# A change to a kernel

A Trainium2 kernel in raw Bass. Each change is traced through the code before it is run; then its result is given, and at the end why.

## The inputs

From the reference program:

~~~python
D_MODEL = 1024
BATCH = 1
SEQ = 256
DEPTH = 2
DEC_BATCH = 1
DEC_SEQ = 512
PAST_LEN = 128
GRID_W = 64
N_MIXERS = 2
N_RET_LAYERS = (DEPTH + 1) // 2
N_NA_LAYERS = DEPTH // 2
RET_HEADS = 4
RET_QK_DIM = D_MODEL // RET_HEADS
RET_V_DIM = 2 * D_MODEL // RET_HEADS
RET_CHUNK = 128
ROPE_THETA = 10000.0
NA_HEADS = 16
NA_HEAD_DIM = D_MODEL // NA_HEADS
NA_MAX_ROWS = 8
NA_WIN_COLS = 16
NA_Q_COLS = 16
NA_BAND_COLS = 32
N_EXPERTS = 16
EC_CAPACITY = 2
D_FF_EXPERT = D_MODEL
PLE_DIM = 256
NORM_EPS = 1e-6
kernel_name = "hybrid_retention_natten_ec_encoder"
F32 = jnp.float32
_drawn_inputs = setup_inputs
def setup_inputs(seed: int = 0) -> dict:
    key = jax.random.key(seed)
    ks = jax.random.split(key, 24)
    def nrm(k, shape, scale):
        return jax.random.normal(k, shape, F32) * scale
    def gain(k, shape):
        return 1.0 + 0.05 * jax.random.normal(k, shape, F32)
    D = D_MODEL
    base_logit = jnp.asarray(np.log(2.0 ** (5 + np.arange(RET_HEADS)) - 1.0), F32)
    return {
        "x_prompt": nrm(ks[0], (BATCH, SEQ, D), 1.0),
        "x_sample": nrm(ks[1], (DEC_BATCH, DEC_SEQ, D), 1.0),
        "p_prompt": nrm(ks[2], (DEPTH, BATCH, SEQ, PLE_DIM), 1.0),
        "p_sample": nrm(ks[3], (DEPTH, DEC_BATCH, DEC_SEQ, PLE_DIM), 1.0),
        "ret_w_in": nrm(ks[4], (N_RET_LAYERS, D, 6 * D), D ** -0.5),
        "ret_decay_logit": base_logit[None, None, :] + nrm(ks[5], (N_RET_LAYERS, 2, RET_HEADS), 0.1),
        "ret_gn_w": gain(ks[6], (N_RET_LAYERS, 2 * D)),
        "ret_w_out": nrm(ks[7], (N_RET_LAYERS, 2 * D, D), (2 * D) ** -0.5),
        "na_w_in": nrm(ks[8], (N_NA_LAYERS, D, 3 * D), D ** -0.5),
        "na_rpb": nrm(ks[9], (N_NA_LAYERS, NA_HEADS, 2 * NA_MAX_ROWS - 1, 2 * NA_WIN_COLS - 1), 0.1),
        "na_w_out": nrm(ks[10], (N_NA_LAYERS, D, D), D ** -0.5),
        "mix_norm": gain(ks[11], (DEPTH, D)),
        "ffn_norm": gain(ks[12], (DEPTH, D)),
        "ple_norm": gain(ks[13], (DEPTH, D)),
        "router_w": nrm(ks[14], (DEPTH, D, N_EXPERTS), D ** -0.5),
        "exp_w_gate": nrm(ks[15], (DEPTH, N_EXPERTS, D, D_FF_EXPERT), D ** -0.5),
        "exp_w_up": nrm(ks[16], (DEPTH, N_EXPERTS, D, D_FF_EXPERT), D ** -0.5),
        "exp_w_down": nrm(ks[17], (DEPTH, N_EXPERTS, D_FF_EXPERT, D), D_FF_EXPERT ** -0.5),
        "ple_w_up": nrm(ks[18], (DEPTH, PLE_DIM, D), PLE_DIM ** -0.5),
        "ple_w_gate": nrm(ks[19], (DEPTH, D, D), D ** -0.5),
        "final_norm": gain(ks[20], (D,)),
    }
def setup_inputs(seed=0):
    import zlib
    import numpy as np
    out = dict(_drawn_inputs(seed))
    spreads = {}
    factors = {'na_rpb': 3.38, 'ple_norm': 3.877}
    for name, (base, spread) in spreads.items():
        noise = np.random.default_rng([zlib.crc32(name.encode()), seed]).standard_normal(out[name].shape)
        drawn = base * np.exp(spread * noise) if base else spread * noise
        out[name] = __import__('jax').numpy.asarray(drawn.astype(out[name].dtype))
    for name, factor in factors.items():
        out[name] = (out[name] * factor).astype(out[name].dtype)
    return out
~~~

## The kernel

This version passes the check below. Parts that the changes do not touch are left out, as marked.

~~~python
from contextlib import ExitStack
import numpy as np
import concourse.bass as bass
from concourse import mybir
ALU = mybir.AluOpType
ACT = mybir.ActivationFunctionType
AX_X = mybir.AxisListType.X
F32 = mybir.dt.float32
F32R = mybir.dt.float32r
BF16 = mybir.dt.bfloat16
U32 = mybir.dt.uint32
P = 128
D = 1024
DT = D // P
SEQ_P, SEQ_S = 256, 512
TOK = SEQ_P + SEQ_S
TT = TOK // P
GROUPS = [(0, SEQ_P), (SEQ_P, SEQ_S)]
HALF = 512
# ... lines 20 to 24 left out
STRIP = SEQ_S + SEQ_S - P
STRIP0 = SEQ_S - P
GRID_W = 64
NA_HEADS, NA_DH = 16, 64
QUAD = 4
QUADS = NA_HEADS // QUAD
ROWS_P, ROWS_S = SEQ_P // GRID_W, SEQ_S // GRID_W
COLS_P, COLS_S = P // ROWS_P, P // ROWS_S
# ... lines 33 to 35 left out
WIDE_S, WIDE_P = 3 * COLS_S, 3 * COLS_P
A_P = 2 * ROWS_P - 1
A0_P = RPB_A // 2 - (ROWS_P - 1)
EXPERTS = 16
CAP_P, CAP_S = 2 * SEQ_P // EXPERTS, 2 * SEQ_S // EXPERTS
CAP = CAP_P + CAP_S
PLE = 256
MASKED = -1e30
# ... lines 44 to 49 stand in the diff
    return base + i * per if per else base
class Plan:
    def __init__(self, n):
        self.count = [0] * n
        self.where = {}
    def add(self, phase, keys, passes=1):
        places = [place for _, place in keys]
        local = {}
        for key, place in keys:
# ... lines 59 to 66 left out
class Chain:
    def __init__(self, eng, sem):
        self.eng, self.sem, self.base, self.local, self.i, self.per = eng, sem, 0, 0, 0, 0
    def link(self, ins):
        ins.then_inc(self.sem, 1)
        self.local += 1
        self.eng.wait_ge(self.sem, at(self.base + self.local, self.per, self.i))
# ... lines 74 to 99 left out
        nt = unit(u)[4]
# ... lines 101 to 143 left out
def na_pieces(u, more):
    out = []
    for c, (steps, before) in enumerate(NA_SPLITS):
        for k, step in enumerate(steps):
# ... lines 148 to 158 left out
    before = NA_DENSE.get(u - 1)
    ready = before[0] if before and before[1][-1] == 1 and (more or before[0][0][0] != "n") else None
    return part(u), part(u - 2), part(u - 4) if u % 2 == 0 else None, part(u - 4), dense, ready
def na_keys(more):
# ... lines 163 to 176 left out
    for k in keys:
# ... lines 178 to 180 left out
        banks = place.get(kind, [6, 7])
        out.append((k, banks[n % len(banks)]))
    return out
# ... lines 184 to 190 stand in the diff
            return ctx.enter_context(nc.sbuf_tensor(name, shape, dt))
        def sem(name):
            return ctx.enter_context(nc.semaphore(name))
# ... lines 194 to 196 left out
        bias_p = nc.dram_tensor("bias_p", [COLS_P, NA_HEADS, A_P, WIDE_P], F32, kind="Internal").ap()
        KB = 1024
        arena = nc.sbuf_base + (-nc.sbuf_base) % 64
        sb("arena", [P, (arena - nc.sbuf_base + 200 * KB) // 4])
        def put(name, shape, at_kb, dt=F32):
            return nc.alloc_sbuf_tensor_at(name, shape, dt, offset=arena + int(at_kb * KB))
# ... lines 203 to 206 left out
        w_parts = [put(f"w_parts{k}", [P, 2, 2048], kb, F32R) for k, kb in enumerate((96, 112, 128, 160))]
        resid = put("resid", [P, TT, D], 144)
        xn = put("xn", [P, 2, D], 168)
        xn_first = [put(f"xn_first{t}", [P, D], kb) for t, kb in enumerate((64, 68, 72, 76, 60, 84))]
        xn_mid = [put(f"xn_mid{t}", [P, D], kb) for t, kb in enumerate((176, 180, 60, 84, 168, 192))]
        xn_late = [put(f"xn_late{t}", [P, D], kb) for t, kb in enumerate((168, 172, 66, 70, 74, 78))]
# ... lines 213 to 217 left out
        r_qk_low = [[put(f"r_qk_low{g}{j}", [P, 2, GROUPS[g][1]], 184 + (2, 8)[g] * j, F32R) for j in range(2)]
# ... lines 219 to 221 left out
        r_qk_full = [[put(f"r_qk_full{g}{j}", [P, 2, GROUPS[g][1]], 184 + (2, 8)[g] * j) for j in range(2)]
# ... lines 223 to 230 left out
        r_og = [put(f"r_og{t}", [P, 512], kb) for t, kb in enumerate((184, 186, 192, 194))]
        r_gn = put("r_gn", [P, 2 * D], 168)
        m_x = put("m_x", [CAP, D], 144)
        m_silu = put("m_silu", [CAP, 2, HALF], 148)
        m_hid = put("m_hid", [CAP, D], 152)
        m_y = put("m_y", [CAP, D], 156)
# ... lines 237 to 244 stand in the diff
        e_p = put("e_p", [P, TT, PLE], 44)
        e_us = put("e_us", [P, TT, D], 50)
        e_sig = put("e_sig", [P, 2, HALF], 90)
        n_qk = [put(f"n_qk{k}", [P, 4, TOK], kb, F32R) for k, kb in enumerate((48, 188))]
# ... lines 249 to 254 left out
        n_w = [put(f"n_w{f}", [P, 2, 2048], kb, F32R) for f, kb in enumerate((48, 176))]
        ident = sb("ident", [P, P])
        ident16 = sb("ident16", [P, P], BF16)
        mask = sb("mask", [P, MASK_W], BF16)
        rw_parts = [sb(f"rw_parts{k}", [P, 2, DT, EXPERTS], F32R) for k in range(2)]
        sumsq = sb("sumsq", [P, 8])
        meansq = sb("meansq", [P, 8])
        rstd = sb("rstd", [P, 8])
        minus_half = sb("minus_half", [P, 8])
        lg = sb("lg", [P, 2 * RET_HEADS])
# ... lines 265 to 273 stand in the diff
        idx_out = sb("idx_out", [CAP, 1], U32)
        rsm = sb("rsm", [P, 4, 8])
        mx = sb("mx", [P, 2])
        nmx = sb("nmx", [P, 2])
        den = sb("den", [P, 2, QUAD])
        rden = sb("rden", [P, QUAD])
        bank = [ctx.enter_context(nc.psum_tensor(f"bank{b}", [P, HALF], F32)) for b in range(8)]
# ... lines 281 to 283 left out
        def plan_moe(l):
            psum.add(f"route{l}", ([((k, t, c), (2 * t + c) % 4) for k, t, c in norm_keys(1, (0, 1))] if l == 0 else []) +
                     [(("lg", 0), 4), (("lt", 0), 5), (("aff", 0), 4), ("gate", 6), ("idx", 7)])
            psum.add(f"rows{l}", moe_x)
            psum.add(f"first{l}", moe_gu + moe_x)
            psum.add(f"moe{l}", moe_gu + moe_h + moe_x + moe_y, EXPERTS - 2)
            psum.add(f"last{l}", moe_gu + moe_h + moe_y)
            psum.add(f"down{l}", [("h0", 4), ("h1", 5)] + moe_y)
        def plan_ple(l):
            keys = [(("u", t, f), (2 * t + f) % 4) for t in range(TT) for f in range(2)]
            keys += [(("T2", t, c), 4 + c) for t in range(2) for c in range(2)]
            for t in range(TT):
                keys += [(("g", t, f), (2 * t + k) % 4) for k, f in enumerate(halves(t))]
# ... lines 297 to 300 left out
            psum.add(f"ple{l}", keys)
        def plan_inputs(l):
            psum.add(f"inputs{l}", [(("pt", j), j) for j in range(TT // 2)])
        def halves(t):
            return (0, 1) if t < TT - 1 else (1, 0)
        psum.add("ret", psum_keys(ret_keys()))
# ... lines 307 to 309 left out
        psum.add("na0", [(k, 6 + n % 2) for n, k in enumerate(NA_NEXT)])
        psum.add("tail3", [(("T3", TT - 1, c), 4 + c) for c in range(2)])
        psum.add("na", na_keys(True), QUADS - 1)
# ... lines 313 to 337 left out
        def plan_chunks(phase, kind, passes=1):
            raw_loads.add(phase, [((c, k), buffer_of(phase, c)) for c, (n, _) in enumerate(chunks[kind]) for k in range(n)],
                          passes)
            splits_n.add(phase, [((c, k), 0) for c in range(len(chunks[kind])) for k in range(pieces_of(phase))], passes)
            if phase == "ret":
                goes_on.add(phase, [(c, 0) for c, (_, end) in enumerate(chunks[kind]) if end is None], passes)
# ... lines 344 to 358 left out
        ret_th, ple_th, na_th = sem("ret_th"), [sem(f"ple_th{l}") for l in range(2)], sem("na_th")
        na_tl = sem("na_tl")
        dve_step, pool_step = sem("dve_step"), sem("pool_step")
# ... lines 362 to 367 stand in the diff
        norm_sq = [sem(f"norm_sq{n}") for n in range(7)]
        norm_rs = [sem(f"norm_rs{n}") for n in range(7)]
        norm_rows = [sem(f"norm_rows{n}") for n in range(7)]
# ... lines 371 to 375 left out
        ret_rot, ret_qk_high, ret_qk_low = sem("ret_rot"), sem("ret_qk_high"), sem("ret_qk_low")
        ret_v_high, ret_s_high, ret_s_low = sem("ret_v_high"), sem("ret_s_high"), sem("ret_s_low")
        ret_var, ret_rstd, ret_og = sem("ret_var"), sem("ret_rstd"), sem("ret_og")
# ... lines 379 to 385 stand in the diff
        moe_wl = [sem(f"moe_wl{l}") for l in range(2)]
        moe_wused = [sem(f"moe_wused{l}") for l in range(2)]
        moe_th = [sem(f"moe_th{l}") for l in range(2)]
# ... lines 389 to 399 left out
        def fill(pe, phase, key, i=0):
            b, first, per, _ = psum.get(phase, key, i)
            if first > 1 or per:
                pe.wait_ge(bank_free[b], at(first - 1, per, i))
            return bank[b], bank_full[b]
        def filled(eng, phase, key, i=0):
# ... lines 406 to 408 left out
        def matmuls_done(eng, phase, key, i=0):
            b, _, _, n = psum.get(phase, key, i)
            eng.wait_ge(bank_full[b], n)
        def drained(eng, phase, key, i=0):
# ... lines 413 to 445 left out
        def high_of_chunk(act, phase, c, i=0, dst=None, pieces=None):
            n_dmas = chunks[phase.rstrip("01") if phase[0] in "pr" else phase][c][0]
            b, first, per, _ = raw_loads.get(phase, (c, n_dmas - 1), 0)
            for k in pieces or range(pieces_of(phase)):
                if k == 0:
                    act.wait_ge(raw_full[b], at(16 * first, 16 * per, i))
                cols = piece(phase, k)
                nc.scalar.copy((d_parts[:, b, 0, :] if dst is None else dst)[:, cols], raw[:, b, cols]).then_inc(part_h, 1)
        def low_of_chunk(dve, phase, c, i=0, dst=None, pieces=None):
            b = buffer_of(phase, c)
            high, low = (d_parts[:, b, 0, :], d_parts[:, b, 1, :]) if dst is None else dst
            for k in pieces or range(pieces_of(phase)):
                cols = piece(phase, k)
# ... lines 459 to 473 left out
        def tile_rows(src, t, order):
            if not order:
                return [(src[t * P:(t + 1) * P, :], resid[:, t, :])]
            rows, cols, first, k = (ROWS_P, COLS_P, 0, t) if t < 2 else (ROWS_S, COLS_S, SEQ_P, t - 2)
# ... lines 478 to 501 left out
        def _(sp):
# ... lines 503 to 505 left out
            sp.dma_start(gain[:, 0, :], mix_norm[0:1, :].broadcast_to([P, D])).then_inc(first_gain_in, 16)
            def block_of(w, t0, nt, first, n):
                return w.rearrange("(t p) f -> p t f", p=P)[:, bass.ds(t0, nt), bass.ds(first, n)]
            def chunk(phase, c, *srcs):
                b = buffer_of(phase, c)
                nt, n = srcs[0].shape[1], srcs[0].shape[2]
                dst = raw[:, b, 0:nt * n * len(srcs)].rearrange("p (t f) -> p t f", t=nt)
                for k, src in enumerate(srcs):
                    sp.dma_start(dst[:, :, k * n:(k + 1) * n], src).then_inc(raw_full[b], 16)
# ... lines 515 to 523 left out
            def shifted(first, n_a, wide):
                v = na_rpb_padded[first:first + 64]
                return bass.AP(tensor=v.tensor, offset=v.offset,
                               ap=[[RPB_A * RPB_B, NA_HEADS], [RPB_B, n_a], [1, wide]])
# ... lines 528 to 534 left out
            for c in range(len(RET_CHUNKS)):
                if c >= 16:
                    bias_rows(c - 16)
                if c == 2:
                    sp.dma_start(cos_t[:], rope_cos).then_inc(const_in, 16)
                    sp.dma_start(sin_t[:], rope_sin).then_inc(const_in, 16)
                    sp.dma_start(r_diff[:, :], row_minus_col).then_inc(const_in, 16)
                if c == 3:
# ... lines 543 to 548 stand in the diff
                    raw_free(sp, "ret", c - 2)
                chunk("ret", c, *ret_chunk(c))
            def moe_loads(l, *before):
                def load(c, n, place=None):
                    place = c if place is None else place
                    w = (exp_w_gate, exp_w_up, exp_w_down)[c // 4]
                    dst = wt[:, place // 2, place % 2 * 2048:place % 2 * 2048 + 2048].rearrange("p (t f) -> p t f", t=2)
                    sp.dma_start(dst, block_of(w[l, n], 2 * (c % 4), 2, 0, D)).then_inc(slot_full[place], 16)
# ... lines 557 to 638 left out
        def _(pool):
            chain = Chain(pool, pool_step)
# ... lines 641 to 663 left out
            def stored_group(l, g):
# ... lines 665 to 667 left out
                if l:
                    rows, cols = ((ROWS_P, COLS_P), (ROWS_S, COLS_S))[g]
# ... lines 670 to 681 left out
            def mixture(l, order):
                rows_stored(pool, l)
                drained(pool, f"route{l}", "idx")
                def gather(e):
                    if isinstance(e, int):
                        rows = idx_t[:, e:e + 1]
                    else:
                        chain.link(nc.gpsimd.tensor_copy(idx_in[:], idx_t[:, bass.ds(e, 1)]))
                        hold(pool)
                        rows = idx_in[:, :]
                    nc.gpsimd.indirect_dma_start(
                        out=m_x[:, :], out_offset=None, in_=rows_normed[l],
                        in_offset=bass.IndirectOffsetOnAxis(ap=rows, axis=0)).then_inc(moe_rows[l], 16)
                def scatter(phase, i, n, rows=m_y):
# ... lines 696 to 701 left out
                    nc.gpsimd.indirect_dma_start(
                        out=rows_summed[l], out_offset=bass.IndirectOffsetOnAxis(ap=idx_out[:, :], axis=0),
                        in_=rows[:, :], in_offset=None, compute_op=ALU.add).then_inc(moe_added[l], 16)
# ... lines 705 to 709 left out
                for part in (*m_xt, *m_hidt):
                    nc.gpsimd.memset(part[:, :, CAP:P].bitcast(F32), 0.0).then_inc(moe_pad[l], 1)
# ... lines 712 to 725 left out
                rows = natural_rows if l else column_rows
# ... lines 727 to 730 left out
            def load_bias(q, g):
                rows, cols, table, w, lo = ((ROWS_P, COLS_P, bias_p, WIDE_P, 8 * WIDE_S),
                                            (ROWS_S, COLS_S, bias_s, WIDE_S, 0))[g]
                for r in range(rows):
                    a = rows - 1 - r
                    src = table[:, bass.ds(q * QUAD, QUAD), a:a + rows, :].rearrange("c h a w -> c h (a w)")
                    pool.dma_start(bias[r * cols:(r + 1) * cols, :, lo:lo + rows * w], src).then_inc(na_bias[g], 16)
            for t in range(TT):
                root(0, t)
            pool.dma_start(r_gn[:, :], ret_gn_w.broadcast_to([P, 2 * D])).then_inc(gn_in, 16)
# ... lines 741 to 773 left out
        def _(act):
# ... lines 775 to 792 left out
            def high_columns(n, t, phase, kind):
                for c in range(2):
                    b, _ = filled(act, phase, (kind, t, c))
                    nc.scalar.copy(xt[0][:, 4 * c:4 * c + 4, t * P:(t + 1) * P],
# ... lines 797 to 805 left out
                high_of_chunk(act, "ret", c)
            def strip_exp(u):
                act.wait_ge(strip_arg, UNITS[u][0] + 1)
# ... lines 809 to 815 stand in the diff
                nc.scalar.activation(x, x, ACT.Exp).then_inc(moe_exp[l], 1)
            def queries_high(u):
                g, n = unit(u)[1], unit(u)[3]
                for j in range(2):
                    act.wait_ge(ret_rot, 2 * u + j + 1)
                    nc.scalar.copy(r_qk[:, 2 * j:2 * j + 2, 0:n], r_qk_full[g][j][:, :, :])\
                        .then_inc(ret_qk_high, 1)
            def scores_high(u):
                n, nt = unit(u)[3:]
                for t in range(nt):
                    drained(act, "ret", ("s", u, t))
                    nc.scalar.copy(r_s[0][:, t, 0:n], r_s_full[:, t, 0:n]).then_inc(ret_s_high, 1)
# ... lines 828 to 833 left out
            for u in range(len(UNITS)):
                nt = unit(u)[4]
                def transposed(t):
                    b, _ = filled(act, "ret", ("tr", u, t))
                    nc.scalar.copy(r_ot[0][:, :, t * P:(t + 1) * P],
# ... lines 839 to 847 left out
                if u == 1:
                    act.wait_ge(late_in, 2 * 16)
                    nc.scalar.copy(rw_parts[0][:], rw[:]).then_inc(rw_h, 1)
# ... lines 851 to 859 left out
                for t in range(nt):
                    b, _ = filled(act, "ret", ("v", u, t))
                    nc.scalar.copy(r_v[0][:, t, :], b[:, :]).then_inc(ret_v_high, 1)
# ... lines 863 to 889 left out
            def mixture(l, order):
                def high(phase, key, i, dst, c):
                    b, _ = filled(act, phase, key, i)
                    nc.scalar.copy(dst[:, 4 * c:4 * c + 4, 0:CAP],
                                   b[:, 0:4 * CAP].rearrange("p (f n) -> p f n", f=4)).then_inc(moe_th[l], 1)
# ... lines 895 to 905 left out
                def expert(phase, i, n):
                    more = phase in ("first", "moe")
                    up = (lambda k: k) if phase == "first" else (lambda k: (i, k)) if phase == "moe" else (lambda k: n + k - 1)
                    def silu(f):
                        b, done = filled(act, f"{phase}{l}", f"g{f}", i)
                        nc.scalar.activation(m_silu[:, f, :], b[0:CAP, :], ACT.Silu).then_inc(done, 1)
# ... lines 912 to 983 left out
            def embedding(l):
                n, phase = 3 * l + 2, f"ple{l}"
                def up(a, z):
                    for k in range(a, z):
                        t, f = k // 2, k % 2
                        b, done = filled(act, phase, ("u", t, f))
                        nc.scalar.copy(e_us[:, t, f * HALF:(f + 1) * HALF], b[:, :]).then_inc(done, 1)
                def gate(t, k):
# ... lines 992 to 1030 left out
            def product_out(phase, key, q, i=0):
                kind, k = key
                a, w = (0, SEQ_P) if kind[0] == "n" else (SEQ_P, SEQ_S)
                if kind[-1] == "k":
# ... lines 1035 to 1037 left out
                    else:
                        nc.scalar.copy(n_qk[0][:, k, a:a + w], b[:, 0:w]).then_inc(na_high, 1)
                elif kind[-1] == "v" and k % 2 == 0:
                    b, done = filled(act, phase, key, i)
                    nc.scalar.copy(n_v[:, k, :], b[:, 0:256]).then_inc(done, 1)
# ... lines 1043 to 1050 left out
            def attended(t):
                drained(act, "nal", ("o", t))
                nc.scalar.copy(xt[0][:, :, t * P:(t + 1) * P], n_ot[:, :, t * P:(t + 1) * P]).then_inc(na_th, 1)
            def attention(phase, q, i):
                n = len(na_units())
                for u in range(NA_STEPS):
# ... lines 1057 to 1059 left out
                    if trans and u % 2 == 0:
                        w = NA_KEYS[trans[0]][1] * P
                        b, done = filled(act, phase, ("pt", u - 2), i)
                        nc.scalar.copy(n_pt[:, 0, 0:w], b[:, 0:w]).then_inc(done, 1)
# ... lines 1064 to 1108 left out
        def _(pe):
            def transposes(phase, key, srcs, i=0, w=P):
                b, full = fill(pe, phase, key, i)
                for c, src in enumerate(srcs):
                    k = src.shape[0]
                    last = nc.tensor.transpose(b[:, c * w:(c + 1) * w], src, ident[0:k, 0:k])
                last.then_inc(full, 1)
            def keep_busy(phase, key, n):
                b, _ = fill(pe, phase, key)
                for _ in range(n):
                    nc.tensor.transpose(b[:, 0:P], ident[:, :], ident[:, :])
# ... lines 1120 to 1129 left out
            def logits(l, g):
                columns_ready(1 + 3 * l, GROUP_TILES[g])
                first, n = GROUPS[g]
                part_products([rw_parts[k][:, l, :, :] for k in range(2)], lambda k, m, j: xt[k][:, j, first:first + n],
                              route_phase(l, g), [("lg", g)], DT, lambda m: slice(0, EXPERTS), True, True, m=EXPERTS)
            def logit_tiles(l, g):
# ... lines 1136 to 1149 stand in the diff
                    if first:
                        b, full = fill(pe, phase, key, i)
                    else:
                        b, full = bank[psum.get(phase, key, i)[0]], bank_full[psum.get(phase, key, i)[0]]
                    for j in range(tiles):
                        for wk, xk in ((0, 0), (1, 0), (0, 1)):
# ... lines 1156 to 1158 left out
                            ins = nc.tensor.matmul(b[0:m, 0:rhs.shape[-1]], lhs, rhs,
                                                   start=(first and j == 0 and wk == xk == 0),
                                                   stop=(last and j == tiles - 1 and xk == 1))
                    if last:
                        ins.then_inc(full, 1)
                if not last and done is not None:
                    ins.then_inc(done, 1)
            def chunk_parts(phase, c, i=0, tiles=4, wide=HALF, dst=None):
                pe.wait_ge(part_l, splits_n.get(phase, (c, pieces_of(phase) - 1), i)[3])
                both = (d_parts[:, buffer_of(phase, c), :, :] if dst is None else dst[:, :, :])[:, :, 0:tiles * wide]
# ... lines 1169 to 1176 left out
            def queries_keys(u, between=None):
                _, _, first, n, _ = unit(u)
                two_chunks("qk", u, [("qk", u, f) for f in range(4)], lambda k, a, j: xt[k][:, j, first:first + n],
                           lambda f: slice(f * P, (f + 1) * P), between)
# ... lines 1181 to 1236 left out
                                      [("out", u, t, f)], 4, None, True, True)
            def mixture(l):
                logits(l, 0)
# ... lines 1240 to 1249 stand in the diff
                        transposes(phase, f"x{c}", [m_x[:, (4 * c + k) * P:(4 * c + k + 1) * P] for k in range(4)],
                                   e, CAP)
                def product_of_parts(phase, key, lhs, i, between=None):
                    both = [fill(pe, f"{phase}{l}", f"{key}{f}", i) for f in range(2)]
                    for k in range(4):
# ... lines 1255 to 1257 left out
                        for f, (b, full) in enumerate(both):
# ... lines 1259 to 1264 left out
                            if k == 3:
                                last.then_inc(full, 1)
# ... lines 1267 to 1270 left out
                def hidden_columns(phase, i):
                    for f in range(2):
                        transposes(f"{phase}{l}", f"h{f}", [m_hid[:, (4 * f + k) * P:(4 * f + k + 1) * P] for k in range(4)],
                                   i, CAP)
                def expert(phase, i, n):
# ... lines 1276 to 1285 left out
                    if phase == "first":
                        rows(f"first{l}", i, n + 1)
# ... lines 1288 to 1387 left out
            def attention(phase, q, i):
                for u in range(NA_STEPS):
# ... lines 1390 to 1397 left out
                    if score and score[1] % 2 == 0:
# ... lines 1399 to 1401 left out
                        for qk, kk in ((0, 0), (1, 0), (0, 1)):
                            for k, (b, full) in enumerate(both):
                                rows = slice(k * NA_DH, (k + 1) * NA_DH)
# ... lines 1405 to 1407 left out
                                if kk == 1:
                                    last.then_inc(full, 1)
# ... lines 1410 to 1457 left out
        def _(dve):
            chain = Chain(dve, dve_step)
# ... lines 1460 to 1503 left out
            def rotary(u):
                n = unit(u)[3]
                for j in range(2):
# ... lines 1507 to 1509 left out
                    v.tensor_tensor(t2, b[:, 0:n], sin_t[:, 0:n], ALU.mult).then_inc(done, 1)
                    b, done = filled(dve, "ret", ("qk", u, 2 * j + 1))
                    chain.link(v.tensor_tensor(t1, b[:, 0:n], sin_t[:, 0:n], ALU.mult))
                    v.tensor_tensor(t3, b[:, 0:n], cos_t[:, 0:n], ALU.mult).then_inc(done, 1)
# ... lines 1514 to 1516 left out
                    v.tensor_tensor(turned[:, 1, :], t2, t3, ALU.add).then_inc(ret_rot, 1)
# ... lines 1518 to 1535 left out
            def decayed(u):
                n, nt = unit(u)[3:]
                dve.wait_ge(strip_set, UNITS[u][0] + 1)
                for t in range(nt):
                    b, done = filled(dve, "ret", ("s", u, t))
                    v.scalar_tensor_tensor(out=r_s_full[:, t, 0:n], in0=b[:, 0:n], scalar=RET_DK ** -0.5,
                                           in1=r_strip[:, STRIP0 - t * P:STRIP0 - t * P + n],
                                           op0=ALU.mult, op1=ALU.mult).then_inc(done, 1)
            def centred(u, t):
# ... lines 1545 to 1547 left out
                chain.link(v.bn_stats(stats[:, k, :], b[:, :]))
                v.bn_aggr(mv[:, k, :], stats[:, k, :]).then_inc(ret_var, 1)
                dve.wait_ge(ret_var, tiles_before(u) + t + 1)
                v.scalar_tensor_tensor(out=r_og[t][:, :], in0=b[:, :], scalar=mv[:, k, 0:1],
                                       in1=r_gn[:, h * 512:(h + 1) * 512], op0=ALU.subtract, op1=ALU.mult)\
                    .then_inc(done, 1)
            def gated(u, t):
# ... lines 1555 to 1558 left out
                v.scalar_tensor_tensor(out=r_og[t][:, :], in0=r_og[t][:, :], scalar=mvr[:, k:k + 1],
                                       in1=r_tmp[:, t, :], op0=ALU.mult, op1=ALU.mult).then_inc(ret_og, 1)
            def transposed(u, t):
                b, done = filled(dve, "ret", ("tr", u, t))
                dve.wait_ge(ret_th, tiles_before(u) + t + 1)
                s_t = slice(t * P, (t + 1) * P)
                v.tensor_tensor(r_ot[1][:, :, s_t], b[:, :].rearrange("p (f n) -> p f n", f=4),
                                r_ot[0][:, :, s_t].bitcast(F32), ALU.subtract).then_inc(done, 1)
            def added(u, t, f):
                b, done = filled(dve, "ret", ("out", u, t, f))
                r = resid[:, unit(u)[2] // P + t, f * HALF:(f + 1) * HALF]
                v.tensor_tensor(r, r, b[:, :], ALU.add).then_inc(done, 1)
            def wide(x):
                return x.rearrange("p (t a) -> p t a", a=1).broadcast_to([P, x.shape[1], EXPERTS])
            def of_group(l, g):
                a, z = GROUP_TILES[g][0], GROUP_TILES[g][-1] + 1
                return m_lg[l][:, a:z, :], rsm[:, 0, a:z], rsm[:, 1, a:z], rsm[:, 2, a:z]
            def shifted_logits(l, g):
                x, smax, _, _ = of_group(l, g)
                b, done = filled(dve, route_phase(l, g), ("lt", g))
                raw_x = b[:, 0:EXPERTS * x.shape[1]].rearrange("p (t e) -> p t e", e=EXPERTS)
                chain.link(v.tensor_reduce(smax, raw_x, AX_X, ALU.max))
                v.tensor_tensor(x, raw_x, wide(smax), ALU.subtract).then_inc(done, 1)
                drained(dve, route_phase(l, g), ("lt", g))
                dve.sem_inc(moe_sub[l], 1)
            def normalised(l, g):
                x, _, ssum, srec = of_group(l, g)
# ... lines 1586 to 1619 stand in the diff
            for t in range(2):
                scaled(0, t)
            low_ret("qk0", 0)
# ... lines 1623 to 1692 left out
            shifted_logits(0, 1)
            centred(LAST, 0)
            normalised(0, 1)
# ... lines 1696 to 1701 stand in the diff
            eight_best(0, 1, 1)
            transposed(LAST, 1)
            low_ret("o1", LAST)
# ... lines 1705 to 1712 left out
                scaled(1, t)
            eight_best(0, 1, 5)
            for t in range(2):
# ... lines 1716 to 1723 stand in the diff
                eight_best(0, 0, k)
            gates_and_rows(0)
            def mixture(l, order):
                def low(phase, key, i, parts, c, count):
                    b, done = filled(dve, phase, key, i)
                    dve.wait_ge(moe_th[l], count)
                    k = slice(4 * c, 4 * c + 4)
                    v.tensor_tensor(parts[1][:, k, 0:CAP], b[:, 0:4 * CAP].rearrange("p (f n) -> p f n", f=4),
                                    parts[0][:, k, 0:CAP].bitcast(F32), ALU.subtract).then_inc(done, 1)
# ... lines 1733 to 1738 left out
                def hidden(phase, f, i):
                    drained(dve, f"{phase}{l}", f"g{f}", i)
                    b, done = filled(dve, f"{phase}{l}", f"u{f}", i)
                    v.tensor_tensor(m_hid[:, f * HALF:(f + 1) * HALF], m_silu[:, f, :], b[0:CAP, :], ALU.mult)\
# ... lines 1743 to 1745 left out
                for c in range(2):
                    low(f"rows{l}", f"x{c}", 0, m_hidt, c, c + 1)
# ... lines 1748 to 1785 left out
            def embedding(l):
                n, phase = 3 * l + 2, f"ple{l}"
                def gated(t, k):
                    f, u = halves(t)[k], 2 * t + k
                    cols = slice(f * HALF, (f + 1) * HALF)
                    drained(dve, phase, ("u", t, f))
                    drained(dve, phase, ("g", t, f))
                    v.tensor_tensor(e_us[:, t, cols], e_sig[:, k, :], e_us[:, t, cols], ALU.mult).then_inc(ple_gated[l], 1)
# ... lines 1794 to 1821 left out
            def product_out(phase, key, i=0):
                kind, k = key
                a, w = (0, SEQ_P) if kind[0] == "n" else (SEQ_P, SEQ_S)
                if kind[-1] == "k":
# ... lines 1826 to 1828 left out
                    if k < 2:
                        v.scalar_tensor_tensor(out=low, in0=b[:, 0:w], scalar=NA_DH ** -0.5, in1=high.bitcast(F32),
                                               op0=ALU.mult, op1=ALU.subtract).then_inc(done, 1)
# ... lines 1832 to 1844 left out
            def masked(u, q):
# ... lines 1846 to 1851 left out
                rows, cols, wide_, lo = ((ROWS_P, COLS_P, WIDE_P, 8 * WIDE_S),
# ... lines 1853 to 1856 left out
                v.tensor_tensor(by_row(n_b[:, u % 2, 0:nk * P]), by_row(mask[:, m0:m0 + nk * P]), bb[:, rel:rel + nk],
                                ALU.add).then_inc(na_mask, 1)
# ... lines 1859 to 1907 left out
            for c in range(2, 4):
                low_of_chunk(dve, "naout", c, dst=(n_w[c - 2][:, 0, :], n_w[c - 2][:, 1, :]))
            for t in (4, 5):
                attended(t)
            def closed(t, f):
                b, done = filled(dve, "naout", ("out", t, f))
                r = resid[:, t, f * HALF:(f + 1) * HALF]
                v.tensor_tensor(r, r, b[:, :], ALU.add).then_inc(done, 1)
# ... lines 1916 to 1944 left out
                norm_low(4, t)
            for k in range(4, 7):
                eight_best(1, 1, k)
# ... lines 1948 to 1954 stand in the diff
            gates_and_rows(1)
            mixture(1, 1)
            embedding_weights(1)
            embedding(1)
def shape_constants():
    half = RET_DK // 2
    inv = np.float32(10000.0) ** (-np.arange(0, RET_DK, 2, dtype=np.float32) / np.float32(RET_DK))
    ang = inv.astype(np.float32)[:, None] * np.arange(SEQ_S, dtype=np.float32)[None, :]
    diff = np.arange(STRIP, dtype=np.float32)[None, :] - STRIP0 - np.arange(P, dtype=np.float32)[:, None]
    def window(rows, cols, tile, first, n):
        q = tile * cols + np.tile(np.arange(cols), rows)
        k = np.concatenate([(first + j) * cols + np.tile(np.arange(cols), rows) for j in range(n)])
        start = np.clip(q - NA_WIN // 2, 0, GRID_W - NA_WIN)
        ok = (k[None, :] >= start[:, None]) & (k[None, :] < start[:, None] + NA_WIN)
        return np.where(ok, 0.0, MASKED)
    mask = np.concatenate([window(ROWS_P, COLS_P, 0, 0, 2), window(ROWS_P, COLS_P, 1, 0, 2),
                           window(ROWS_S, COLS_S, 0, 0, 2), window(ROWS_S, COLS_S, 1, 0, 3),
# ... lines 1972 to 1979 stand in the diff
def kernel(**inputs):
    import concourse.bacc as bacc
# ... lines 1982 to 1984 left out
    given = {name: np.ascontiguousarray(inputs[name]) for name in _INS}
    given["na_rpb"] = np.pad(given["na_rpb"].reshape(-1), RPB_PAD)
    given.update(shape_constants())
    for name, a in given.items():
        arrays[f"in_{name}"] = a
        args.append(nc.dram_tensor(f"in_{name}", a.shape, mybir.dt.from_np(a.dtype), kind="ExternalInput").ap())
    for name, rows in (("y_prompt", SEQ_P), ("y_sample", SEQ_S)):
        args.append(nc.dram_tensor(name, (1, rows, D), F32, kind="ExternalOutput").ap())
    build(nc, *args)
    r = run_bass_kernel_spmd(nc, [arrays], core_ids=[0])
    return r.results[0]["y_prompt"], r.results[0]["y_sample"]
~~~

## The check

Each version is built for the chip and then run in the instruction-level simulator with its race detector on. The run must end, and the outputs must be finite and agree with the reference within bounds. A version can fail by a data race, a semaphore race, a deadlock, NaN or inf, wrong values, a read of memory that it has not written, or a refusal by the build. The simulator fills memory that was never written with NaN and refuses most reads of bytes that still belong to an earlier tile. The race detector takes semaphore waits and drains, with what follows from them, as order. Queue order serves between TensorE's matmuls and transposes, except in the row-tile case below; on another engine it does not order a compute instruction's write after an earlier compute instruction's read, whatever the distance. It also counts as data races, when nothing orders them, two engines on one PSUM bank and 32-partition quadrant, reads included; two matmuls from different row tiles of one tiling mode into one bank and quadrant; and two Pool instructions in which different Q7 cores both read or both write the same 16 partitions, the cores being counted from each operand's start partition. A wait on an engine's compute instruction covers its earlier compute instructions. Most reads of SBUF or PSUM bytes last written under another tensor's name are refused, padding included.

## Change 1, to the kernel above

~~~diff
--- before.py
+++ after.py
@@ -44,6 +44,9 @@
 MOE_USES = ["g", "u", "y"]
 RING = 4
 LAST_DOWN = {8: 2, 9: 3, 10: 4, 11: 7}
+TOP = 8
+ROUNDS = (CAP_P // TOP, CAP_S // TOP)
+COPIES = [EXPERTS * n for n in ROUNDS]
 NA_KEYS = [(0, 2, 0), (0, 2, 256), (2, 2, 512), (2, 3, 768), (3, 3, 768), (4, 2, 1152)]
 MASK_W = 1408
 def at(base, per, i):
@@ -184,7 +187,7 @@
 def build(nc, x_prompt, x_sample, p_prompt, p_sample, ret_w_in, ret_decay_logit, ret_gn_w, ret_w_out,
           na_w_in, na_rpb_padded, na_w_out, mix_norm, ffn_norm, ple_norm, router_w, exp_w_gate, exp_w_up,
           exp_w_down, ple_w_up, ple_w_gate, final_norm, rope_cos, rope_sin, row_minus_col, col_mask,
-          y_prompt, y_sample):
+          round_masks, y_prompt, y_sample):
     ctx = ExitStack()
     with ctx:
         def sb(name, shape, dt=F32):
@@ -237,8 +240,9 @@
         m_y2 = put("m_y2", [CAP, D], 148)
         m_xt = [put(f"m_xt{k}", [P, DT, P], 176 + 4 * k, F32R) for k in range(2)]
         m_hidt = [put(f"m_hidt{k}", [P, DT, P], 184 + 4 * k, F32R) for k in range(2)]
-        m_at = [[put(f"m_at{l}{g}", [EXPERTS, GROUPS[g][1]], kb + 2 - 2 * g) for g in range(2)]
+        m_at = [[put(f"m_at{l}{g}", [COPIES[g], GROUPS[g][1]], kb + 2 - 2 * g) for g in range(2)]
                 for l, kb in enumerate((188, 196))]
+        m_rep = [put(f"m_rep{g}", [P, GROUPS[g][1] // P, COPIES[g]], kb) for g, kb in enumerate((90, 88))]
         m_lg = [put(f"m_lg{l}", [P, TT, EXPERTS], kb) for l, kb in enumerate((191, 199))]
         e_w = [put(f"e_w{c}", [P, 2, 2048], kb, F32R) for c, kb in enumerate((16, 74, 176, 16, 32))]
         e_pt = [put(f"e_pt{k}", [P, 2, TOK], 32 + 6 * k, F32R) for k in range(2)]
@@ -265,9 +269,13 @@
         stats = sb("stats", [P, TT, 6])
         mv = sb("mv", [P, TT, 2])
         mvr = sb("mvr", [P, TT])
-        top_v = sb("top_v", [EXPERTS, CAP])
-        top_i = sb("top_i", [EXPERTS, CAP], U32)
-        top_f = sb("top_f", [EXPERTS, CAP])
+        masks = sb("masks", [P, 2 * TOP + EXPERTS])
+        of_round, held_back, of_expert = masks[:, 0:TOP], masks[:, TOP:2 * TOP], masks[:, 2 * TOP:2 * TOP + EXPERTS]
+        top_v = sb("top_v", [P, TOP])
+        top_r = sb("top_r", [P, TOP])
+        top_i = sb("top_i", [P, TOP], U32)
+        top_f = sb("top_f", [P, TOP])
+        picked = [[sb(f"picked_{k}{g}", [COPIES[g], (CAP_P, CAP_S)[g]]) for g in range(2)] for k in "gr"]
         gate_t = sb("gate_t", [CAP, EXPERTS])
         idx_t = sb("idx_t", [CAP, EXPERTS], U32)
         idx_in = sb("idx_in", [CAP, 1], U32)
@@ -362,6 +370,8 @@
         held = sem("held")
         x_in = [sem(f"x_in{g}") for g in range(2)]
         decay_in, first_gain_in = sem("decay_in"), sem("first_gain_in")
+        masks_in = sem("masks_in")
+        moe_picked = [sem(f"moe_picked{l}") for l in range(2)]
         const_in, bias_table, gn_in, ident_set = sem("const_in"), sem("bias_table"), sem("gn_in"), sem("ident_set")
         late_in = sem("late_in")
         gain_in = [sem(f"gain_in{b}") for b in range(2)]
@@ -379,7 +389,6 @@
         moe_sub = [sem(f"moe_sub{l}") for l in range(2)]
         moe_exp = [sem(f"moe_exp{l}") for l in range(2)]
         moe_aff = [sem(f"moe_aff{l}") for l in range(2)]
-        moe_top = [sem(f"moe_top{l}") for l in range(2)]
         moe_rows = [sem(f"moe_rows{l}") for l in range(2)]
         moe_asked = [sem(f"moe_asked{l}") for l in range(2)]
         moe_wh = [sem(f"moe_wh{l}") for l in range(2)]
@@ -543,6 +552,7 @@
                     sp.dma_start(resid[:, 2:TT, :], x_sample[0].rearrange("(t p) d -> p t d", p=P)).then_inc(x_in[1], 16)
                 if c == 8:
                     sp.dma_start(mask[:], col_mask.bitcast(BF16)).then_inc(late_in, 16)
+                    sp.dma_start(masks[:], round_masks).then_inc(masks_in, 16)
                     sp.dma_start(rw[:, :, :, :].rearrange("p l t e -> p (l t) e"),
                                  router_w.rearrange("l (t p) e -> p (l t) e", p=P)).then_inc(late_in, 16)
                 if c >= 2:
@@ -809,7 +819,7 @@
                 nc.scalar.activation(r_strip[:, :], r_strip[:, :], ACT.Exp).then_inc(strip_set, 1)
             def logit_rows(l, g):
                 b, done = filled(act, route_phase(l, g), ("lg", g))
-                nc.scalar.copy(m_at[l][g][:, :], b[0:EXPERTS, 0:GROUPS[g][1]]).then_inc(done, 1)
+                nc.scalar.copy(m_at[l][g][0:EXPERTS, :], b[0:EXPERTS, 0:GROUPS[g][1]]).then_inc(done, 1)
             def exponents(l, g):
                 act.wait_ge(moe_sub[l], 2 - g)
                 x = m_lg[l][:, GROUP_TILES[g][0]:GROUP_TILES[g][-1] + 1, :]
@@ -1136,14 +1146,15 @@
                 drained(pe, route_phase(l, g), ("lg", g))
                 b, full = fill(pe, route_phase(l, g), ("lt", g))
                 for k in range(len(GROUP_TILES[g])):
-                    last = nc.tensor.transpose(b[:, k * EXPERTS:(k + 1) * EXPERTS], m_at[l][g][:, k * P:(k + 1) * P],
+                    last = nc.tensor.transpose(b[:, k * EXPERTS:(k + 1) * EXPERTS], m_at[l][g][0:EXPERTS, k * P:(k + 1) * P],
                                                ident[0:EXPERTS, 0:EXPERTS])
                 last.then_inc(full, 1)
             def affinities(l, g):
                 pe.wait_ge(moe_aff[l], 2 - g)
                 b, full = fill(pe, route_phase(l, g), ("aff", g))
+                n = ROUNDS[g]
                 for k, t in enumerate(GROUP_TILES[g]):
-                    last = nc.tensor.transpose(b[0:EXPERTS, k * P:(k + 1) * P], m_lg[l][:, t, :], ident[:, :])
+                    last = nc.tensor.transpose(b[0:n * EXPERTS, k * P:(k + 1) * P], m_rep[g][:, k, :], ident[:, :])
                 last.then_inc(full, 1)
             def part_products(parts, x, phase, keys, tiles, weights_stay, first, last, i=0, done=None, m=P):
                 for n, key in enumerate(keys):
@@ -1240,10 +1251,15 @@
                 logit_tiles(l, 0)
                 affinities(l, 0)
                 keep_busy(f"route{l}", "gate", 36)
-                pe.wait_ge(moe_top[l], 1)
-                for key, src in (("gate", top_v), ("idx", top_f)):
-                    b, full = fill(pe, f"route{l}", key)
-                    nc.tensor.transpose(b[0:CAP, 0:EXPERTS], src[:, :], ident[0:EXPERTS, 0:EXPERTS]).then_inc(full, 1)
+                pe.wait_ge(masks_in, 16)
+                banks = [fill(pe, f"route{l}", key) for key in ("gate", "idx")]
+                for g in (1, 0):
+                    for k, (b, full) in enumerate(banks):
+                        pe.wait_ge(moe_picked[l], 2 * (1 - g) + k + 1)
+                        last = nc.tensor.matmul(b[(CAP_S, 0)[g]:(CAP, CAP_S)[g], 0:EXPERTS], picked[k][g][:, :],
+                                                of_expert[0:COPIES[g], :], start=True, stop=True)
+                        if g == 0:
+                            last.then_inc(full, 1)
                 def rows(phase, e, n):
                     pe.wait_ge(moe_rows[l], at(16, 16, n))
                     for c in range(2):
@@ -1586,34 +1602,45 @@
                 dve.wait_ge(moe_exp[l], 2 - g)
                 chain.link(v.tensor_reduce(ssum, x, AX_X, ALU.add))
                 chain.link(v.reciprocal(srec, ssum))
-                v.tensor_tensor(x, x, wide(srec), ALU.mult).then_inc(moe_aff[l], 1)
+                nt, n = x.shape[1], ROUNDS[g]
+                each = x.rearrange("p t (a e) -> p t a e", a=1).broadcast_to([P, nt, n, EXPERTS])
+                factor = srec.rearrange("p (t a b) -> p t a b", a=1, b=1).broadcast_to([P, nt, n, EXPERTS])
+                v.tensor_tensor(m_rep[g][:, :, :].rearrange("p t (a e) -> p t a e", e=EXPERTS), each, factor, ALU.mult)                    .then_inc(moe_aff[l], 1)
             def by_expert(l, g):
                 b, done = filled(dve, route_phase(l, g), ("aff", g))
                 n = GROUPS[g][1]
                 if l:
                     rows, cols = ((ROWS_P, COLS_P), (ROWS_S, COLS_S))[g]
                     dst = m_at[l][g][:, :].rearrange("e (r t c) -> e t r c", r=rows, c=cols)
-                    src = b[0:EXPERTS, 0:n].rearrange("e (t r c) -> e t r c", r=rows, c=cols)
+                    src = b[0:COPIES[g], 0:n].rearrange("e (t r c) -> e t r c", r=rows, c=cols)
                     for t in range(n // P):
                         last = v.tensor_copy(dst[:, t], src[:, t])
                 else:
-                    last = v.tensor_copy(m_at[l][g][:, :], b[0:EXPERTS, 0:n])
+                    last = v.tensor_copy(m_at[l][g][:, :], b[0:COPIES[g], 0:n])
                 last.then_inc(done, 1)
                 drained(dve, route_phase(l, g), ("aff", g))
             def eight_best(l, g, k):
-                c, n = (k * 8 if g else CAP_S + k * 8), (CAP_P, CAP_S)[g]
-                a = m_at[l][g][:, :]
-                chain.link(v.max(out=top_v[:, c:c + 8], in_=a))
-                chain.link(v.max_index(out=top_i[:, c:c + 8], in_max=top_v[:, c:c + 8], in_values=a))
-                if k * 8 + 8 < n:
-                    chain.link(v.match_replace(out=a, in_to_replace=top_v[:, c:c + 8], in_values=a, imm_value=-1.0))
-            def sample_rows():
-                s = slice(0, CAP_S)
-                chain.link(v.tensor_copy(top_f[:, s], top_i[:, s]))
-                chain.link(v.tensor_scalar(top_f[:, s], top_f[:, s], float(SEQ_P), None, ALU.add))
+                a, n = m_at[l][g][:, :], COPIES[g]
+                chain.link(v.max(out=top_v[0:n, :], in_=a))
+                if k < ROUNDS[g] - 1:
+                    chain.link(v.tensor_scalar(top_r[0:n, :], top_v[0:n, :], held_back[0:n, k:k + 1], None, ALU.max))
+                    chain.link(v.match_replace(out=a, in_to_replace=top_r[0:n, :], in_values=a, imm_value=-1.0))
+            def pick(l, g, k, values):
+                n = ROUNDS[g]
+                dst = picked[k][g][:, :].rearrange("p (r c) -> p r c", c=TOP)
+                each = values[0:COPIES[g], :].rearrange("p (a c) -> p a c", a=1).broadcast_to([COPIES[g], n, TOP])
+                own = of_round[0:COPIES[g], 0:n].rearrange("p (r a) -> p r a", a=1).broadcast_to([COPIES[g], n, TOP])
+                v.tensor_tensor(dst, each, own, ALU.mult).then_inc(moe_picked[l], 1)
+            def picked_rows(l, g):
+                a, n = m_at[l][g][:, :], COPIES[g]
+                chain.link(v.max_index(out=top_i[0:n, :], in_max=top_v[0:n, :], in_values=a))
+                pick(l, g, 0, top_v)
+                chain.link(v.tensor_copy(top_f[0:n, :], top_i[0:n, :]))
+                if g:
+                    chain.link(v.tensor_scalar(top_f[0:n, :], top_f[0:n, :], float(SEQ_P), None, ALU.add))
+                pick(l, g, 1, top_f)
             def gates_and_rows(l):
-                s = slice(CAP_S, CAP)
-                v.tensor_copy(top_f[:, s], top_i[:, s]).then_inc(moe_top[l], 1)
+                picked_rows(l, 0)
                 for key, dst in (("gate", gate_t), ("idx", idx_t)):
                     b, done = filled(dve, f"route{l}", key)
                     v.tensor_copy(dst[:, :], b[0:CAP, 0:EXPERTS]).then_inc(done, 1)
@@ -1696,6 +1723,7 @@
             centred(LAST, 1)
             by_expert(0, 1)
             gated(LAST, 0)
+            dve.wait_ge(masks_in, 16)
             eight_best(0, 1, 0)
             gated(LAST, 1)
             transposed(LAST, 0)
@@ -1716,8 +1744,8 @@
                 norm_low(1, t)
             for k in (6, 7):
                 eight_best(0, 1, k)
+            picked_rows(0, 1)
             shifted_logits(0, 0)
-            sample_rows()
             normalised(0, 0)
             by_expert(0, 0)
             for k in range(CAP_P // 8):
@@ -1948,7 +1976,7 @@
             shifted_logits(1, 0)
             eight_best(1, 1, 7)
             normalised(1, 0)
-            sample_rows()
+            picked_rows(1, 1)
             by_expert(1, 0)
             for k in range(CAP_P // 8):
                 eight_best(1, 0, k)
@@ -1972,8 +2000,13 @@
                            window(ROWS_S, COLS_S, 3, 2, 2)], axis=1)
     assert mask.shape[1] == MASK_W and half == P
     mask_bits = (np.ascontiguousarray(mask, dtype=np.float32).view(np.uint32) >> 16).astype(np.uint16)
+    group = np.arange(P) // EXPERTS
+    k = np.arange(TOP)[None, :]
+    masks = np.concatenate([group[:, None] == k, 4.0 * (group[:, None] <= k),
+                            np.arange(P)[:, None] % EXPERTS == np.arange(EXPERTS)[None, :]], axis=1)
     return {"rope_cos": np.cos(ang).astype(np.float32), "rope_sin": np.sin(ang).astype(np.float32),
-            "row_minus_col": diff.astype(np.float32), "col_mask": mask_bits}
+            "row_minus_col": diff.astype(np.float32), "col_mask": mask_bits,
+            "round_masks": masks.astype(np.float32)}
 _INS = ["x_prompt", "x_sample", "p_prompt", "p_sample", "ret_w_in", "ret_decay_logit", "ret_gn_w", "ret_w_out",
         "na_w_in", "na_rpb", "na_w_out", "mix_norm", "ffn_norm", "ple_norm", "router_w", "exp_w_gate", "exp_w_up",
         "exp_w_down", "ple_w_up", "ple_w_gate", "final_norm"]
~~~

### Trace

1. The hunks, in order.
 - Constants: TOP=8, ROUNDS=(4, 8), COPIES=[64, 128].
 - `build` gains `round_masks`.
 - `m_at` grows from 16 to 64/128 partitions at the same bytes. New `m_rep[0]` is at 90 KB and `m_rep[1]` at 88 KB.
 - `top_*` become [P, 8]. `masks`, `top_r` and `picked` are new.
 - Semaphores `masks_in` and `moe_picked` come in, and `moe_top` goes.
 - SP loads `masks` at c == 8.
 - ACT `logit_rows` and the PE logit transposes are narrowed to 0:EXPERTS.
 - The PE affinity transposes read `m_rep`. Gate and index transposes become four matmuls into banks 6 and 7.
 - DVE: `normalised`, `by_expert`, `eight_best`, `pick`, `picked_rows` and the call sites.
 - Host: the mask table.

2. Constants and arguments. CAP_P = 32, CAP_S = 64, CAP = 96, so 32/8 = 4 and 64/8 = 8. `round_masks` is the last key that `given.update` adds, and it stands after `col_mask` in the signature. Its columns number 8 + 8 + 16 = 32, which is `2 * TOP + EXPERTS`, with 128 rows. The bool and float pieces concatenate to float and are cast to float32.

3. Do the copies give the right top sets? Partition r*16+e holds copy r of expert e. `held_back[p, k]` is 4.0 where r <= k, else 0.
 - Round 0: copy 0 gets `top_r` = 4.0, which no softmax value matches, so it keeps everything. Copies 1 to 7 replace their best eight by -1.0.
 - Round 3: copies 0 to 3 are held, and 4 to 7 lose a fourth eight.
 - Round 6: only copy 7 still replaces. Round 7 only takes the max.
 Copy r has thus lost r eights, so its final `top_v` is its own eight. Group 0 does the same with four copies. `max_index` runs on the same final array, since the last round replaces nothing. A `max` with 0 leaves nonnegative affinities alone.

4. Replication. `m_rep` is viewed as [P, nt, n, 16]. `each` repeats the exponentials and `factor` repeats `srec`, all with four dims. Sizes are [P, 4, 8, 16] for g=1 and [P, 2, 4, 16] for g=0. The transposes give 128 x 512 and 64 x 256, each within one 2 KiB bank. `by_expert` copies `b[0:COPIES[g]]` over every partition of `m_at` before any max. ACT filled only rows 0:16, and the logit transposes read only those.

5. Does the wider affinity output disturb its bank? It now reaches all four quadrants, while `fill` waits on `bank_free` for the whole bank. No quadrant was shared separately.

6. Matmuls. out[c, e] = sum over p of picked[p, c] * of_expert[p, e]. Column c = 8r + j is nonzero only in copy r, and the second factor keeps p % 16 == e, so one term survives. For g=1, K = 128, M = 64 and the output is partitions 0:64. For g=0, K = 64, M = 32 and the output is 64:96, a legal start. Slots match the old order, sample first. The +256 is applied for g=1 only, and indices up to 767 are small. All operands are F32 in SBUF.

7. Does the second `start=True` wipe the first group? The Trainium skill's PSUM page says the clearing covers the bank times the quadrants written. Group 1 writes quadrants 0 and 1, group 0 quadrant 2, and only bits are cleared. The two write disjoint quadrants, so row tiles raise no conflict between them. DVE reads `b[0:CAP, 0:EXPERTS]`, rows 0 to 95, and all are written.

8. Semaphores. DVE increments `moe_picked[l]` as: g=1 gates 1, g=1 rows 2, g=0 gates 3, g=0 rows 4. PE waits `2 * (1 - g) + k + 1` = 1, 2, 3, 4. `full` is incremented once per bank, on g=0, and PE completes in order, so the plan's one fill each holds. `masks_in` has one DMA, reaches 16, and is waited for by DVE before the first `eight_best` and by PE before `of_expert`. Filling both banks up front asks only for earlier drains, and the gate drain does not feed the index fill.

9. Can DVE overwrite `top_v` while `pick` still reads it? `pick(l, g, 0, top_v)` is unchained, but the next `chain.link(v.tensor_copy(top_f...))` is waited for, and that wait covers it. `pick(l, g, 1, top_f)` writes its own `picked`. The later `shifted_logits` or by-group chains come before `top_f` is rewritten. Each of `max`, the held-back max, `match_replace` and `max_index` is chained, as same-engine read-after-write requires per the Trainium skill's VectorE page.

10. Is `picked` rewritten in layer 1 under PE's layer-0 read? `gates_and_rows(0)` waits through `filled` for both banks, after all four matmuls. The same wait stands before any layer-1 `pick`.

11. `m_at` on more partitions. `m_at[0]` covers 188 to 191 KB and `m_at[1]` 196 to 199 KB. Neighbours there, such as `m_hidt[1]` at 188 and `n_qk[1]` at 188 to 200, span all partitions, so rows 0:16 already needed the ordering. `m_hidt` padding comes after Pool's `drained(... "idx")`, hence after the last max.

12. `m_rep[1]` covers 88 to 90 KB and `m_rep[0]` 90 to 90.5 KB. `xn_first[5]` and `xn_mid[3]` end at 88. `e_w[1]` (74 to 90) and `e_sig` (90 to 94) belong to the embedding phase. `xn_late` ends at 82 and `w_parts` begin at 96. The question is `wt`: `LAST_DOWN` and `place // 2` show twelve 8 KB places, which would end at 96 if based at 0. A prefetch of place 11 would then have to follow PE's affinity transposes. The base and SP's waits are left out, as are the retention buffers nearby. No printed line shows a clash, yet none closes it.

13. Space outside the arena: `top_*` took 3*384 = 1152 bytes. The new ones take 128 + 4*32 + 2*(128 + 256) = 1024. The semaphore count rises by one.

14. Weighing. Selection, matmul placement, counters, chains and operand legality close on printed lines. The riskiest access is `m_rep` in the shared arena. Its writer and PE reader are ordered by `moe_aff`, while its neighbours in time are only partly visible. The forecast is a pass, with a data race at 88 KB as the remaining danger.

Verdict before the run: it passes the check (chance of passing: 69 in 100).

### Result

The version passed the check. It also gave the right result on a Trainium2 chip.

## Why change 1 passed

A near version was refused by the build:

~~~text
AssertionError: matmul: the stationary operand (lhsT) lowers to [[96, 128], [0, 8], [1, 16]], which must be a [K, M] pattern with exactly one free dimension (got 3 dims including the partition dim); slice or rearrange lhsT so its free dims merge (the compiler back end: "RHS AP can only have one free dimension")
  line 2023, in kernel: build(nc, *args)
  line 1117, in build: @block.tensor
  line 1233, in _: affinities(0, 1)
  line 1157, in affinities: last = nc.tensor.transpose(b[0:COPIES[g], k * P:(k + 1) * P], copies, ident[:, :])
~~~

From that version to this one:

~~~diff
--- before.py
+++ after.py
@@ -243,4 +243,5 @@
         m_at = [[put(f"m_at{l}{g}", [COPIES[g], GROUPS[g][1]], kb + 2 - 2 * g) for g in range(2)]
                 for l, kb in enumerate((188, 196))]
+        m_rep = [put(f"m_rep{g}", [P, GROUPS[g][1] // P, COPIES[g]], kb) for g, kb in enumerate((90, 88))]
         m_lg = [put(f"m_lg{l}", [P, TT, EXPERTS], kb) for l, kb in enumerate((191, 199))]
         e_w = [put(f"e_w{c}", [P, 2, 2048], kb, F32R) for c, kb in enumerate((16, 74, 176, 16, 32))]
@@ -1154,6 +1155,5 @@
                 n = ROUNDS[g]
                 for k, t in enumerate(GROUP_TILES[g]):
-                    copies = m_lg[l][:, t, :].rearrange("p (a e) -> p a e", a=1).broadcast_to([P, n, EXPERTS])
-                    last = nc.tensor.transpose(b[0:COPIES[g], k * P:(k + 1) * P], copies, ident[:, :])
+                    last = nc.tensor.transpose(b[0:n * EXPERTS, k * P:(k + 1) * P], m_rep[g][:, k, :], ident[:, :])
                 last.then_inc(full, 1)
             def part_products(parts, x, phase, keys, tiles, weights_stay, first, last, i=0, done=None, m=P):
@@ -1603,5 +1603,8 @@
                 chain.link(v.tensor_reduce(ssum, x, AX_X, ALU.add))
                 chain.link(v.reciprocal(srec, ssum))
-                v.tensor_tensor(x, x, wide(srec), ALU.mult).then_inc(moe_aff[l], 1)
+                nt, n = x.shape[1], ROUNDS[g]
+                each = x.rearrange("p t (a e) -> p t a e", a=1).broadcast_to([P, nt, n, EXPERTS])
+                factor = srec.rearrange("p (t a b) -> p t a b", a=1, b=1).broadcast_to([P, nt, n, EXPERTS])
+                v.tensor_tensor(m_rep[g][:, :, :].rearrange("p t (a e) -> p t a e", e=EXPERTS), each, factor, ALU.mult)                    .then_inc(moe_aff[l], 1)
             def by_expert(l, g):
                 b, done = filled(dve, route_phase(l, g), ("aff", g))
~~~

The easiest place to break was feeding eight copies of the affinities to a PE transpose. The message gives the rule: the stationary operand must be "a [K, M] pattern with exactly one free dimension".

The near version passed `m_lg[l][:, t, :]`, viewed as `"p (a e) -> p a e"` and broadcast to `[P, n, EXPERTS]`. In `affinities(0, 1)` this lowers to `[[96, 128], [0, 8], [1, 16]]`: row step 96 = 6*16, then a repeat with step 0 and count 8, then 16 elements. A step of 0 cannot merge with the unit-step run, so the build stopped there.

This version makes the copies real. `normalised` writes them with one DVE `tensor_tensor` into `m_rep[g]`, and the broadcasts are that instruction's inputs. The transpose then reads `m_rep[g][:, k, :]`, which is 128 adjacent elements for g=1 and 64 for g=0: one free dimension.

The copy is ordered too. The DVE write increments `moe_aff[l]`, and PE waits `2 - g` before it reads. In layer 1 the buffer is rewritten only after the layer 0 `by_expert` has waited through `filled` for those transposes.

The simulator run found no clash at 88 to 90.5 KB, where `m_rep` lies. The separate chip run gave the right result.

The trace in hindsight. The forecast was right. Steps 3, 6, 8 and 9 decided it: copy r loses r eights, the two products land on rows 0:64 and 64:96, the counts are 1, 2, 3, 4, and the chains order the DVE work.

Step 4 gave the right shapes, 128 x 512 and 64 x 256, but did not test whether the stationary operand has one free dimension. That is the limit the near version met.

Step 5 is false in "It now reaches all four quadrants" for group 0: its output has 64 rows, two quadrants; only group 1's 128 rows reach four.

Step 12 rested on left-out lines for the base of `wt` and SP's waits. The pass settles that doubt for the simulator's check; the lines themselves remain unprinted.

To carry over. When a change replicates data for a PE transpose or matmul, lower the stationary slice to steps and counts and check that its free dimensions merge into one. A step-0 repeat in front of a unit-step run does not merge, so a stationary operand cannot take it; writing the copies out first, as here, is one cure.
